# A change to a kernel

A Trainium2 kernel in raw Bass. Each change is traced through the code before it is run; then its result is given, and at the end why.

## The inputs

From the reference program:

~~~python
D_MODEL = 1024
BATCH = 1
SEQ = 512
DEPTH = 2
DEC_BATCH = 1
DEC_SEQ = 32
PAST_LEN = 128
CHUNK = 64
Q_BLOCK = 128
N_A_LAYERS = DEPTH // 2
N_B_LAYERS = DEPTH - N_A_LAYERS
SB_HEAD_DIM = 64
SB_HEADS = D_MODEL // SB_HEAD_DIM
SB_WIDTH = SB_HEADS * SB_HEAD_DIM
MLA_NOPE = 128
MLA_ROPE = 64
MLA_V = 128
MLA_QK = MLA_NOPE + MLA_ROPE
MLA_HEADS = D_MODEL // MLA_V
MLA_WIDTH = MLA_HEADS * MLA_V
KV_LORA = D_MODEL // 2
Q_LORA = D_MODEL // 2
ROPE_THETA = 10000.0
EPS = 1e-6
NEG_BIG = -1e30
kernel_name = "sb_mla_yoco_stream_step"
_drawn_inputs = setup_inputs
def setup_inputs(seed: int = 0) -> dict:
    key = jax.random.key(seed)
    ks = iter(jax.random.split(key, 32))
    def nrm(shape, scale=1.0):
        return jax.random.normal(next(ks), shape, jnp.float32) * scale
    def gain(shape):
        return 1.0 + 0.1 * nrm(shape)
    d = D_MODEL
    return {
        "x_prompt": nrm((BATCH, SEQ, d)),
        "x_sample": nrm((DEC_BATCH, DEC_SEQ, d)),
        "cache_sb_k": nrm((N_A_LAYERS, DEC_BATCH, PAST_LEN, SB_HEADS, SB_HEAD_DIM)),
        "cache_sb_v": nrm((N_A_LAYERS, DEC_BATCH, PAST_LEN, SB_HEADS, SB_HEAD_DIM)),
        "cache_mla_latent": nrm((DEC_BATCH, PAST_LEN, KV_LORA)),
        "cache_mla_kpe": nrm((DEC_BATCH, PAST_LEN, MLA_ROPE)),
        "g_pre_a": gain((N_A_LAYERS, d)),
        "w_in_a": nrm((N_A_LAYERS, d, 4 * SB_WIDTH), d ** -0.5),
        "g_q_a": gain((N_A_LAYERS, SB_HEAD_DIM)),
        "g_k_a": gain((N_A_LAYERS, SB_HEAD_DIM)),
        "w_o_a": nrm((N_A_LAYERS, SB_WIDTH, d), SB_WIDTH ** -0.5),
        "g_kv": gain((d,)),
        "w_kv_a": nrm((d, KV_LORA + MLA_ROPE), d ** -0.5),
        "g_kv_a": gain((KV_LORA,)),
        "g_kpe": gain((MLA_ROPE,)),
        "w_kv_b": nrm((KV_LORA, MLA_HEADS * (MLA_NOPE + MLA_V)), KV_LORA ** -0.5),
        "g_knope": gain((MLA_NOPE,)),
        "g_pre_b": gain((N_B_LAYERS, d)),
        "w_in_b": nrm((N_B_LAYERS, d, Q_LORA + MLA_WIDTH), d ** -0.5),
        "g_qa": gain((N_B_LAYERS, Q_LORA)),
        "w_q_b": nrm((N_B_LAYERS, Q_LORA, MLA_HEADS * MLA_QK), Q_LORA ** -0.5),
        "g_qn": gain((N_B_LAYERS, MLA_NOPE)),
        "g_qp": gain((N_B_LAYERS, MLA_ROPE)),
        "w_o_b": nrm((N_B_LAYERS, MLA_WIDTH, d), MLA_WIDTH ** -0.5),
        "g_final": gain((d,)),
    }
def setup_inputs(seed=0):
    import zlib
    import numpy as np
    out = dict(_drawn_inputs(seed))
    spreads = {}
    factors = {'g_q_a': 3.416, 'g_knope': 8.0, 'g_pre_b': 5.516, 'g_qa': 8.0, 'g_qn': 8.0, 'g_qp': 8.0}
    for name, (base, spread) in spreads.items():
        noise = np.random.default_rng([zlib.crc32(name.encode()), seed]).standard_normal(out[name].shape)
        drawn = base * np.exp(spread * noise) if base else spread * noise
        out[name] = __import__('jax').numpy.asarray(drawn.astype(out[name].dtype))
    for name, factor in factors.items():
        out[name] = (out[name] * factor).astype(out[name].dtype)
    return out
~~~

## The kernel

This version passes the check below. Parts that the changes do not touch are left out, as marked.

~~~python
from contextlib import ExitStack
import numpy as np
import concourse.bass as bass
from concourse import mybir
F32 = mybir.dt.float32
F32R = mybir.dt.float32r
BF16 = mybir.dt.bfloat16
ALU = mybir.AluOpType
ACT = mybir.ActivationFunctionType
AX = mybir.AxisListType
P = 128
D = 1024
KD = D // P
SEQ, SMP, PAST = 512, 32, 128
NT = SEQ // P
TT = NT + 1
TOK = SEQ + SMP
HALF = TOK // 2
FLAT = KD * TOK + P - SMP
HD = 64
NP = D // P
# ... lines 22 to 24 left out
NH = 8
MP = NH // 2
NOPE, ROPE, VD = 128, 64, 128
# ... lines 28 to 30 left out
LT = TT + 1
KEYS = TOK + PAST
SKEY = SMP + PAST
EPS = 1e-6
BIG = -1e30
G_OA, G_LAT, G_KPE, G_QA, G_GATE, G_D, G_OB = NP, NP + 2, NP + 3, NP + 4, NP + 5, NP + 7, NP + 7 + MP
# ... lines 37 to 39 left out
PIECES = 4
COLS = {g: KD * 512 for g in range(G_OB + 2)}
COLS[G_LAT], COLS[G_KPE] = KD * LA, KD * LB
for _g in range(G_D, G_OB):
    COLS[_g] = KL * WD
# ... lines 45 to 63 left out
CD = TT + LT
CHUNKS = [(w, t) for t in range(LT) for w in "QK" if (w, t) != ("Q", TT)]
CHUNK_D = {s: n for n, s in enumerate(CHUNKS)}
TURN = {"Q": "X", "K": "Y"}
STEP_D = [("Q", 0), ("P", 5), ("N", 0), ("K", 0), ("S", 0), ("N", 1), ("R", 0), ("Q", 1), ("X", 0), ("S", 1),
          ("N", 2), ("Y", 0), ("R", 1), ("T", 0), ("K", 1), ("S", 2), ("N", 3), ("W", 0), ("R", 2), ("O", 0),
          ("T", 1), ("Q", 2), ("S", 3), ("X", 1), ("N", 4), ("R", 3), ("K", 2), ("Y", 1), ("Q", 3), ("T", 2),
          ("S", 4), ("N", 5), ("W", 1), ("R", 4), ("T", 3), ("X", 2), ("S", 5), ("N", 6), ("R", 5), ("T", 4),
          ("K", 3), ("N", 7), ("Y", 2), ("S", 6), ("W", 2), ("R", 6), ("O", 1), ("T", 5), ("X", 3), ("Q", 4),
          ("S", 7), ("R", 7), ("N", 8), ("T", 6), ("K", 4), ("Y", 3), ("N", 9), ("W", 3), ("S", 8), ("R", 8),
          ("T", 7), ("K", 5), ("X", 4), ("N", 10), ("T", 8), ("Y", 4), ("O", 2)]
FILL_D = []
for _j, _chunk in enumerate(CHUNKS):
    FILL_D.append(_chunk)
    if _j:
        FILL_D.append(("N", _j - 1))
    if _j in (2, 4, 6, 8):
        FILL_D.append(("W", (_j - 2) // 2))
    if _j > 2:
# ... lines 83 to 93 stand in the diff
def order_d(p):
    return FILL_D if p < 0 else STEP_D if p + 1 < MP else LAST_D
def rope_tables():
    half = ROPE // 2
    inv = np.float32(10000.0) ** (-np.arange(half, dtype=np.float32) / np.float32(half))
    pos = np.zeros(TT * P, np.float32)
    pos[:SEQ] = np.arange(SEQ)
    pos[SEQ:TOK] = PAST + np.arange(SMP)
# ... lines 102 to 104 left out
def build(nc, a, out, scratch):
# ... lines 106 to 116 left out
    y_p, y_s, k_p, v_p, lat_p, kpe_p, k_s, v_s, lat_s, kpe_s = out
# ... lines 118 to 121 left out
    with ExitStack() as ctx:
        base = (nc.sbuf_base + 63) // 64 * 64
        arena = nc.sbuf_usable_end - base
# ... lines 125 to 133 left out
        def keep(name, shape, dt=F32):
            return place(name, shape, dt)[0]
        def alias(name, shape, off, dt=F32):
            return place(name, shape, dt, off)
# ... lines 138 to 144 left out
        g_col = keep("g_col", [P, 3, KD])
        o_rope = at[0]
        o_rope = at[0]
        cos_t = keep("cos_t", [P, TT, ROPE // 2])
        sin_t = keep("sin_t", [P, TT, ROPE])
        hs, o = alias("hs", [P, KD, SMP], o_rope)
        g_s, _ = alias("g_s", [P, 2, HD], o)
        neg_half = keep("neg_half", [P, 4])
        lat_ss = keep("lat_ss", [P, 2 * TT, 3])
        lat_ms = keep("lat_ms", [P, 2 * TT, 2])
        lat_r = keep("lat_r", [P, 2 * TT, 2])
        sq_pe = keep("sq_pe", [P, ROPE])
        pe_tmp = keep("pe_tmp", [P, 3, ROPE])
        ssq = keep("ssq", [P, 2, 4])
        msq = keep("msq", [P, 2, 4])
        rstd = keep("rstd", [P, 2, 4])
# ... lines 161 to 166 stand in the diff
        raw = keep("raw", [P, KD * 512])
        whi = [keep(f"whi{s}", [P, KD * 512], F32R) for s in range(2)]
        wlo = [keep(f"wlo{s}", [P, KD * 512], F32R) for s in range(2)]
        o_ht = at[0]
        ht = [keep(f"ht{s}", [P, FLAT], F32R) for s in ("hi", "lo")]
        o_gt = at[0]
        gt = [keep(f"gt{s}", [P, FLAT], F32R) for s in ("hi", "lo")]
        o_s = at[0]
        x_in, _ = alias("x_in", [P, TT, D], o_gt)
        qkt, o = alias("qkt", [P, 2, 2, SEQ], o_s)
# ... lines 177 to 220 left out
        sg = sg_flat[:, :].rearrange("p (h t) -> p h t", h=NH)
        q2t, o = alias("q2t", [P, 2, 3, TOK], o_ht)
        k2t, o = alias("k2t", [P, 2, 2, KEYS], o)
        o_k2t = o
        wt2, o = alias("wt2", [P, NT, SEQ], o)
# ... lines 226 to 232 left out
        prob, o = alias("prob", [P, 2, SEQ], o)
        ghi, o = alias("ghi", [P, FLAT], o_gt, F32R)
        assert o <= o_sg
        glo, o = alias("glo", [P, FLAT], o_s, F32R)
        g_fin, _ = alias("g_fin", [P, D], o)
# ... lines 238 to 243 stand in the diff
        PRJ, SCR, TRB, OUT, XB = bank[0:2], bank[2:4], bank[4:6], bank[6], bank[7]
        def sem(name):
            return ctx.enter_context(nc.semaphore(name))
        s_hi = sem("s_hi")
        s_lo = sem("s_lo")
        s_lo_dve = sem("s_lo_dve")
        s_raw = [sem(f"s_raw{j}") for j in range(PIECES)]
# ... lines 251 to 268 left out
        s_latn = sem("s_latn")
        s_kper = sem("s_kper")
        s_latout = sem("s_latout")
        s_proj2 = sem("s_proj2")
        s_proj = sem("s_proj")
        s_od2 = sem("s_od2")
        s_x2in = [sem(f"s_x2in{i}") for i in range(TT)]
        s_gfin = sem("s_gfin")
        s_yn = sem("s_yn")
        s_yout = sem("s_yout")
# ... lines 279 to 305 left out
        s_yprod = sem("s_yprod")
# ... lines 307 to 318 left out
        s_xev2 = sem("s_xev2")
# ... lines 320 to 326 left out
        s_zeros_e = sem("s_zeros_e")
        s_go_hi = sem("s_go_hi")
        s_go_lo = sem("s_go_lo")
        s_ysum = sem("s_ysum")
        s_row_ss = sem("s_row_ss")
# ... lines 332 to 335 left out
        s_lat_ss = sem("s_lat_ss")
        s_sqk = sem("s_sqk")
        s_sum2 = sem("s_sum2")
        s_mean2 = sem("s_mean2")
# ... lines 340 to 345 stand in the diff
        s_rs = sem("s_rs")
        s_lat_ms = sem("s_lat_ms")
        s_lat_r = sem("s_lat_r")
        s_rs2 = sem("s_rs2")
# ... lines 350 to 352 left out
        def begun(v):
            return not isinstance(v, int) or v > 0
        def chunk_bank(q, par, c):
            return (PRJ + TRB)[c % 4] if q == 0 else PRJ[(par + c) % 2]
        def raw_count(g):
            return 32 * (g + 1)
# ... lines 359 to 363 left out
        def three(eng, dst, pairs, ready=None):
            n = len(pairs)
            for k, (st, mv) in enumerate(pairs):
# ... lines 367 to 370 left out
                mm = eng.matmul(dst, st[1], mv[0], start=False, stop=(k == n - 1))
# ... lines 372 to 374 left out
        def _(sp):
            def load_group(g, piece, js=range(PIECES)):
                for j in js:
                    if not isinstance(g, int) or g:
# ... lines 379 to 382 left out
                        sp.wait_ge(s_hi, PIECES * (g - 1) + split)
                        sp.wait_ge(s_lo, PIECES * (g - 1) + split)
# ... lines 385 to 401 left out
            def load_late(g, js=range(PIECES)):
                if g < NP:
                    load_pair(g, js)
                elif g < G_LAT:
                    load_cols(g, w_oa, (g - G_OA) * 512, 512, js)
                elif g == G_LAT:
                    load_cols(g, w_kva, 0, LA, js)
                elif g == G_KPE:
                    load_cols(g, w_kva, LA, LB)
                elif g == G_QA:
                    load_cols(g, w_inb, 0, 512)
                elif g < G_D:
                    load_cols(g, w_inb, (g - G_GATE + 1) * 512, 512)
                elif g < G_OB:
                    load_heads(g - G_D)
                elif g < G_OB + 2:
                    load_cols(g, w_ob, (g - G_OB) * 512, 512)
# ... lines 419 to 490 left out
            for dst, src in [(cos_t[:, :, :], a["rope_cos"].rearrange("(t p) d -> p t d", p=P)),
                             (sin_t[:, :, :], a["rope_sin"].rearrange("(t p) d -> p t d", p=P))]:
                sp.dma_start(dst, src).then_inc(s_rope_d, 16)
            sp.dma_start(g_lat[:, :], a["g_kv_a"].rearrange("(a n) -> a n", a=1).to_broadcast([P, KV])).then_inc(s_rows_g, 16)
            sp.dma_start(g_qar[:, :], a["g_qa"].to_broadcast([P, KV])).then_inc(s_rows_g, 16)
            load_late(G_KPE)
            for i, t in enumerate(ORDER):
                n = P if t < NT else SMP
                sp.wait_ge(s_x2sum, TT + i + 1)
                sp.dma_start(scratch[t * P:t * P + n, :], x2[0:n, t, :]).then_inc(s_x2out, 16)
# ... lines 501 to 505 left out
            load_late(G_QA)
            for i, t in enumerate(ORDER):
                n = P if t < NT else SMP
                sp.wait_ge(s_latn, i + 1)
                sp.wait_ge(s_kper, i + 1)
                lo_, ko_ = (lat_p, kpe_p) if t < NT else (lat_s, kpe_s)
# ... lines 512 to 532 stand in the diff
                pe.wait_ge(s_hi, PIECES * (g + 1))
                pe.wait_ge(s_lo, PIECES * (g + 1))
            def piece(g, kn=KD):
                def ready(k):
                    if k * PIECES % kn == 0:
                        pe.wait_ge(s_hi, PIECES * g + k * PIECES // kn + 1)
                        pe.wait_ge(s_lo, PIECES * g + k * PIECES // kn + 1)
                        if isinstance(g, int) and g == 0:
                            pe.wait_ge(s_lo_dve, k * PIECES // kn + 1)
                return ready
            def sample_k(k):
                for j in range(3):
                    mm = pe.matmul(XB[j * SMP:(j + 1) * SMP, 0:P], hs[:, k, :],
                                   raw[:, k * 512 + j * P:k * 512 + (j + 1) * P], start=(k == 0), stop=(k == KD - 1),
                                   skip_group_check=True)
                if k % 2:
                    mm.then_inc(s_smp, 1)
            def sample_a(g, xq, n):
                pe.wait_ge(s_xev, XA * xq + n)
                for j in range(PIECES):
                    pe.wait_ge(s_raw[j], raw_count(g))
# ... lines 554 to 556 left out
            def proj_a(q, par, c):
                ready = piece(q) if c == 0 else None
                if c == 0 and isinstance(q, int) and q == 0:
                    def ready(k):
                        if k == KD - 2:
                            turn_x(2)
                        if k % 2 == 0:
                            pe.wait_ge(s_raw[k // 2], raw_count(0))
# ... lines 565 to 575 left out
                mm = three(pe, b[:, 0:3 * P], [
# ... lines 577 to 579 left out
            def gate_a(q, par, j):
# ... lines 581 to 585 left out
                mm = three(pe, b[:, 0:HALF], [
# ... lines 587 to 589 left out
            def xpose_a(q, par, t):
# ... lines 591 to 602 left out
                for m in range(2):
                    mm = pe.transpose(XB[:, m * P:(m + 1) * P], qkn[:, t, m, :], ident[:, :])
# ... lines 605 to 623 left out
            def turn_a(p, par, u):
# ... lines 625 to 629 left out
                for j, o in enumerate(offs):
                    mm = pe.transpose(TRB[ub][:, j * P:(j + 1) * P], wgt[:, ub, o:o + P], ident[:, :])
                mm.then_inc(s_tr, 1)
            def out_a(p, par, o):
# ... lines 634 to 636 left out
                if o == 0:
                    pe.wait_ge(s_vcd[par], 8 * (p - par) + 16)
                    for h in range(2):
# ... lines 640 to 642 left out
                        mm = pe.matmul(OUT[r, 0:SMP], smpn[2 * SMP:3 * SMP, par, r], wts[2 * SMP:3 * SMP, 1, c],
# ... lines 644 to 795 left out
            def qa_turn(t):
                pe.wait_ge(s_lat_lo, LT + t)
                pe.wait_ge(s_latn, TT + t + 1)
                for k in range(KL):
                    mm = pe.transpose(bank[4][:, k * P:(k + 1) * P], qan[:, k * P:(k + 1) * P], ident[:, :])
# ... lines 801 to 851 left out
            def turn_qk(q, what, t):
# ... lines 853 to 860 left out
                for m in range(n):
                    mm = pe.transpose(XB[:, m * P:(m + 1) * P], src[:, t % 2, m * P:(m + 1) * P], ident[:, :])
                mm.then_inc(s_xp2, 1)
            def score_d(p, par, u):
# ... lines 865 to 867 left out
                if u == 0:
                    pe.wait_ge(s_xev2, CD * (p + 1))
                b = SCR[ub]
                if u == 0:
                    for h in range(2):
# ... lines 873 to 875 left out
                        mm = pe.matmul(b[o, 0:SKEY], q2t[r, par, 2, SEQ:TOK], kpet[r, SEQ:KEYS],
                                       start=False, stop=True)
                    mm.then_inc(s_score2, 1)
# ... lines 879 to 885 left out
                pe.matmul(b[:, i * P:(i + 1) * P], ident_b[:, :], chunk_mask[:, :], start=False, stop=True,
                          skip_group_check=True).then_inc(s_score2, 1)
            def turn_d(p, par, u):
# ... lines 889 to 893 left out
                for j, o in enumerate(offs):
                    mm = pe.transpose(TRB[ub][:, j * P:(j + 1) * P], prob[:, ub, o:o + P], ident[:, :])
                mm.then_inc(s_tr2, 1)
            def out_d(p, par, o):
                if begun(3 * p + o):
                    pe.wait_ge(s_od2, 3 * p + o)
                pe.wait_ge(s_wtev2, UA * p + (1 if o == 0 else 1 + NT * o))
                if o == 0:
                    pe.wait_ge(s_act2, CD * (p + 1))
                    for h in range(2):
                        c = slice(h * SMP, (h + 1) * SMP)
                        pe.matmul(OUT[:, c], v2[0:SMP, par, h, NT, :], wts2[0:SMP, 0, c], start=True, stop=False)
                        mm = pe.matmul(OUT[:, c], v2[:, par, h, TT, :], wts2[:, 1, c], start=False, stop=True)
                    mm.then_inc(s_av2, 1)
                    return
                for j in range(NT):
                    mm = pe.matmul(OUT[:, j * P:SEQ], v2[:, par, o - 1, j, :], wt2[:, j, j * P:SEQ],
# ... lines 911 to 929 stand in the diff
                        if not ahead:
                            continue
                        if what == "Q":
                            query_d(p + 1, 1 - par, n)
                        elif what == "K":
                            keyval_d(p + 1, 1 - par, n)
                        elif what in "XY":
                            turn_qk(p + 1, what, n)
                    elif att:
# ... lines 939 to 945 stand in the diff
                            turn_d(p, par, n)
                        elif what == "O":
                            out_d(p, par, n)
            step_d(-1, 1, att=False)
            pe.wait_ge(s_zeros_d, 3)
            pe.wait_ge(s_masks, 7)
# ... lines 952 to 971 stand in the diff
            if g <= G_KPE:
                return s_yprod, TT * (1 + g - G_LAT)
            if g == G_QA:
                return s_lata, TT
            if g <= G_GATE:
                return s_latm, TT
            if g == G_GATE + 1:
                return s_latm, 2 * TT
            return s_proj, CA * NP + NH * (g - G_D + 1)
        def last_reader_d(h):
            if isinstance(h, int) and h < 0:
                return last_reader(G_D + 1)
            return s_proj2, CD * (h + 1)
        def gt_pair(t, p):
            return t[:, bass.ds(p * TOK, TOK)]
# ... lines 987 to 989 left out
        def _(act):
            def split_piece(g, j, slot, cols):
                n = cols // PIECES
                act.wait_ge(s_raw[j], raw_count(g))
                c = slice(j * n, (j + 1) * n)
                nc.scalar.activation(whi[slot][:, c], raw[:, c], ACT.Copy).then_inc(s_hi, 1)
# ... lines 996 to 1001 left out
            def square_x(t):
                n = P if t < NT else SMP
                act.wait_ge(s_x_in[t], 16)
                if begun(XSEQ.index(t)):
                    act.wait_ge(s_row_ss, XSEQ.index(t))
                nc.scalar.activation(dump_x[0:n, :], x_in[0:n, t, :], ACT.Square,
                                     accum_out=row_ss[0:n, 0, t:t + 1]).then_inc(s_row_ss, 1)
            def x_hi(t):
                n = P if t < NT else SMP
                i = XSEQ.index(t)
                for j in range(2):
                    act.wait_ge(s_xt, 2 * i + j + 1)
                    for k in range(KD // 2):
                        K = j * KD // 2 + k
                        last = nc.scalar.activation(ht[0][:, K * TOK + t * P:K * TOK + t * P + n],
# ... lines 1017 to 1166 left out
            def x2_hi(i):
                t = ORDER[i]
                n = P if t < NT else SMP
                for j in range(2):
                    act.wait_ge(s_ct, 2 * i + j + 1)
                    for k in range(KD // 2):
                        K = j * KD // 2 + k
                        src = bank[4 + 2 * (i % 2) + j][:, k * P:k * P + n]
                        for m, dst in ((1, gt[0]), (2, ht[0])):
                            last = nc.scalar.activation(dst[:, K * TOK + t * P:K * TOK + t * P + n], src, ACT.Copy,
# ... lines 1177 to 1205 left out
            for i in range(TT):
# ... lines 1207 to 1215 left out
                nc.scalar.activation(sq_pe[:, :], b[:, KV - LA:LB], ACT.Square,
                                     accum_out=lat_ss[:, i, 1:2]).then_inc(s_lat_ss, 1)
# ... lines 1218 to 1221 left out
            for t in range(TT):
                act.wait_ge(s_latm, TT + t + 1)
                act.wait_ge(s_lat_ss, TT + t)
                nc.scalar.activation(sqc[:, :], QAB[t % 2][:, :], ACT.Square,
                                     accum_out=lat_ss[:, TT + t, 0:1]).then_inc(s_lat_ss, 1)
# ... lines 1227 to 1243 left out
            def chunk_d(q, par, what, t):
# ... lines 1245 to 1253 left out
                nc.scalar.activation(sqd[:, 0:2 * NOPE].rearrange("p (h d) -> p h d", h=2), kv[:, :, 0, :],
                                     ACT.Square).then_inc(s_sqk, 1)
# ... lines 1256 to 1258 left out
                nc.scalar.activation(v2[:, par, :, t, :], kv[:, :, 1, :], ACT.Copy).then_inc(s_act2, 1)
            def xev_d(q, par, what, t):
                c = CHUNK_D["Q" if what == "X" else "K", t]
                act.wait_ge(s_xp2, CD * q + c + 1)
                if what == "X":
                    n = P if t < NT else SMP
                    nc.scalar.activation(q2t[:, par, :, t * P:t * P + n],
                                         XB[:, 0:3 * P].rearrange("p (m c) -> p m c", m=3)[:, :, 0:n],
                                         ACT.Copy).then_inc(s_xev2, 1)
                else:
                    c0, n = [(t * P, P), (SEQ, SMP), (TOK, P)][max(0, t - NT + 1)]
                    nc.scalar.activation(k2t[:, par, :, c0:c0 + n],
                                         XB[:, 0:2 * P].rearrange("p (m c) -> p m c", m=2)[:, :, 0:n],
                                         ACT.Copy).then_inc(s_xev2, 1)
            def exp_d(p, par, u):
# ... lines 1274 to 1278 left out
                nc.scalar.activation(prob[0:r, ub, 0:n], SCR[ub][0:r, 0:n], ACT.Exp, bias=neg_max[0:r, ub:ub + 1],
                                     accum_out=p_sum[0:r, ub:ub + 1]).then_inc(s_expd, 1)
            def wtev_d(p, par, u):
                ub = (par + u) % 2
                act.wait_ge(s_tr2, UA * p + u + 1)
                if u == 0:
                    if begun(3 * p - 2):
                        act.wait_ge(s_av2, 3 * p - 2)
                    nc.scalar.activation(wts2[:, :, :],
                                         TRB[ub][:, 0:2 * P].rearrange("p (j c) -> p j c", j=2)[:, :, 0:2 * SMP],
                                         ACT.Copy).then_inc(s_wtev2, 1)
                    return
                h, i = UNIT_D[u]
                if i == NT - 1:
                    if begun(3 * p + 2 * h):
                        act.wait_ge(s_av2, 3 * p + 2 * h)
                nc.scalar.activation(wt2[:, 0:i + 1, i * P:(i + 1) * P],
# ... lines 1296 to 1302 stand in the diff
                        if not ahead:
                            continue
                        if what in "QK":
                            chunk_d(p + 1, 1 - par, what, n)
                        elif what in "XY":
                            xev_d(p + 1, 1 - par, what, n)
                    elif what == "W":
# ... lines 1310 to 1313 left out
                        split_piece(g, n, g % 2, COLS[g])
                    elif att:
                        if what == "P":
                            xev_d(p, par, "Y", n)
                        elif what == "S":
                            exp_d(p, par, n)
                        elif what == "H":
                            act.wait_ge(s_proj2, CD * MP)
                            act.wait_ge(s_od2, 3 * (MP - 1) + (2 if n == KD - 2 else 0))
                            gated_hi(n)
                        elif what == "T":
                            wtev_d(p, par, n)
            act.wait_ge(s_latout, 32 * TT)
            step_d(-1, 1, att=False)
            for p in range(MP):
# ... lines 1329 to 1340 stand in the diff
                n = cols // PIECES
                c = slice(j * n, (j + 1) * n)
                pool.wait_ge(s_hi, PIECES * g + j + 1)
                nc.gpsimd.tensor_tensor(wlo[slot][:, c], raw[:, c], whi[slot][:, c].bitcast(F32),
                                        ALU.subtract).then_inc(s_lo, 1)
            def split_group(g):
# ... lines 1347 to 1349 left out
                for j in range(PIECES):
                    split_piece(g, j, g % 2, COLS[g])
            def rms_rows(phase, t):
                n = SMP if t == (0 if phase == 1 else NT) else P
                k = TT * phase + (XSEQ.index(t) if phase == 0 else t)
                pool.wait_ge(s_row_ss, k + 1)
                nc.gpsimd.tensor_scalar(row_ms[0:n, phase, t:t + 1], row_ss[0:n, phase, t:t + 1], 1.0 / D, EPS,
                                        ALU.mult, ALU.add).then_inc(s_row_ms, 1)
                pool.wait_ge(s_row_ms, k + 1)
                nc.gpsimd.tensor_tensor(row_r[0:n, phase, t:t + 1], row_ms[0:n, phase, t:t + 1],
                                        neg_half[0:n, 0:1], ALU.pow).then_inc(s_row_r, 1)
            nc.gpsimd.memset(neg_half[:, :], -0.5).then_inc(s_masks, 1)
            nc.gpsimd.memset(ident[:, :], 0.0).then_inc(s_pad, 1)
            pool.wait_ge(s_pad, 1)
            nc.gpsimd.affine_select(out=ident[:, :], in_=ident[:, :], compare_op=ALU.not_equal, fill=1.0,
                                    base=0, pattern=[[-1, P]], channel_multiplier=1).then_inc(s_masks, 1)
            nc.gpsimd.memset(ht[0][:, KD * TOK:FLAT].bitcast(F32), 0.0).then_inc(s_pad, 1)
            nc.gpsimd.memset(ht[1][:, KD * TOK:FLAT].bitcast(F32), 0.0).then_inc(s_pad, 1)
# ... lines 1368 to 1373 left out
            for j in range(PIECES):
                c = slice(j * 2 * 512, j * 2 * 512 + POOL_SHARE)
                pool.wait_ge(s_hi, j + 1)
                nc.gpsimd.tensor_tensor(wlo[0][:, c], raw[:, c], whi[0][:, c].bitcast(F32),
                                        ALU.subtract).then_inc(s_lo, 1)
# ... lines 1379 to 1386 left out
            nc.gpsimd.affine_select(out=seen[:, SEQ - P:SEQ], in_=seen[:, SEQ - P:SEQ], compare_op=ALU.is_gt, fill=1.0,
                                    base=0, pattern=[[-1, P]], channel_multiplier=1).then_inc(s_masks, 1)
            for h in range(2):
                r = slice(h * SMP, (h + 1) * SMP)
                pool.wait_ge(s_masks, 4 + h)
                nc.gpsimd.affine_select(out=seen_s[r, PAST:SKEY], in_=seen_s[r, PAST:SKEY], compare_op=ALU.is_gt,
                                        fill=1.0, base=0, pattern=[[-1, SMP]],
                                        channel_multiplier=1).then_inc(s_masks, 1)
# ... lines 1395 to 1431 left out
            def rms_lat(n):
# ... lines 1433 to 1440 left out
                if n < TT:
                    nc.gpsimd.tensor_scalar(lat_ms[:, n, 1:2], lat_ss[:, n, 1:2], 1.0 / ROPE, EPS,
                                            ALU.mult, ALU.add).then_inc(s_lat_ms, 1)
                    w = 2
                pool.wait_ge(s_lat_ms, 2 * (n + 1) if n < TT else TT + n + 1)
                nc.gpsimd.tensor_tensor(lat_r[:, n, 0:w], lat_ms[:, n, 0:w], neg_half[:, 0:w],
                                        ALU.pow).then_inc(s_lat_r, 1)
# ... lines 1448 to 1457 left out
            for m in range(2):
                pool.wait_ge(s_latm, TT)
                nc.gpsimd.memset(qat[m][:, KL * TOK:QFLAT].bitcast(F32), 0.0).then_inc(s_zeros_d, 1)
# ... lines 1461 to 1471 left out
            def rms_d(q, par, what, t):
# ... lines 1473 to 1475 left out
                pool.wait_ge(s_mean2, CD * q + c + 1)
                nc.gpsimd.tensor_tensor(rstd[:, sl, 0:w], msq[:, sl, 0:w], neg_half[:, 0:w],
                                        ALU.pow).then_inc(s_rs2, 1)
            def step_d(p, par, ahead=True):
                for what, n in order_d(p):
                    if what in "QK" and ahead:
                        rms_d(p + 1, 1 - par, what, n)
# ... lines 1483 to 1493 stand in the diff
            def norm_x(t):
                n = P if t < NT else SMP
                dve.wait_ge(s_row_r, XSEQ.index(t) + 1)
                v.tensor_scalar(x_in[0:n, t, :], x_in[0:n, t, :], row_r[0:n, 0, t:t + 1], None,
                                ALU.mult).then_inc(s_xn, 1)
            def x_lo(t):
                n = P if t < NT else SMP
                i = XSEQ.index(t)
                for j in range(2):
                    dve.wait_ge(s_xt_hi, 2 * i + j + 1)
                    for k in range(KD // 2):
                        K = j * KD // 2 + k
                        c = slice(K * TOK + t * P, K * TOK + t * P + n)
                        if t == NT:
                            hs_k = v.tensor_scalar(hs[:, K, :], XTB[i % 2][j][:, k * P:k * P + n], g_col[:, 0, K:K + 1],
                                                   None, ALU.mult)
                        last = v.scalar_tensor_tensor(out=ht[1][:, c], in0=XTB[i % 2][j][:, k * P:k * P + n],
                                                      scalar=g_col[:, 0, K:K + 1], in1=ht[0][:, c].bitcast(F32),
                                                      op0=ALU.mult, op1=ALU.subtract)
                    last.then_inc(s_xt_lo, 1)
                if t == NT:
                    hs_k.then_inc(s_hs, 1)
            def w_lo(j):
                c = slice(j * 2 * 512 + POOL_SHARE, (j + 1) * 2 * 512)
                dve.wait_ge(s_hi, j + 1)
                v.tensor_tensor(wlo[0][:, c], raw[:, c], whi[0][:, c].bitcast(F32),
                                ALU.subtract).then_inc(s_lo_dve, 1)
# ... lines 1521 to 1531 left out
            v.memset(left[:, :, SEQ:SEQ + 1], 1.0).then_inc(s_gscale, 1)
            dve.wait_ge(s_const_d, 16 * 12)
            v.tensor_scalar(g_qk[:, 0, :, :], g_qk[:, 0, :, :], HD ** -0.5, None, ALU.mult).then_inc(s_gscale, 1)
            v.tensor_scalar(g_q[:, :], g_q[:, :], QK ** -0.5, None, ALU.mult).then_inc(s_gscale, 1)
# ... lines 1536 to 1539 left out
            def split_piece(g, j, slot, cols):
                n = cols // PIECES
                c = slice(j * n, (j + 1) * n)
                dve.wait_ge(s_hi, PIECES * g + j + 1)
                v.tensor_tensor(wlo[slot][:, c], raw[:, c], whi[slot][:, c].bitcast(F32),
                                ALU.subtract).then_inc(s_lo, 1)
# ... lines 1546 to 1587 left out
            def sample_norm(g, par):
# ... lines 1589 to 1594 left out
                for h in range(2):
                    last = v.scalar_tensor_tensor(out=smpn[r, par, h * HD:(h + 1) * HD], in0=smpr[r, h * HD:(h + 1) * HD],
# ... lines 1597 to 1770 left out
            def norm_d(q, par, what, t):
# ... lines 1772 to 1779 left out
                if what == "K":
                    for h in range(2):
                        last = v.scalar_tensor_tensor(out=kn2[:, t % 2, h * NOPE:(h + 1) * NOPE],
# ... lines 1783 to 1787 left out
                for h in range(2):
                    last = v.scalar_tensor_tensor(out=pe_tmp2[:, 0, h * ROPE:(h + 1) * ROPE],
                                                  in0=b[:, h * QK + NOPE:(h + 1) * QK], scalar=rstd[:, sl, 2 + h:3 + h],
                                                  in1=g_q[:, NOPE:QK], op0=ALU.mult, op1=ALU.mult)
                last.then_inc(s_rope2, 1)
                for h in range(2):
                    last = v.scalar_tensor_tensor(out=qn2[:, t % 2, h * NOPE:(h + 1) * NOPE],
                                                  in0=b[:, h * QK:h * QK + NOPE], scalar=rstd[:, sl, h:h + 1],
                                                  in1=g_q[:, 0:NOPE], op0=ALU.mult, op1=ALU.mult)
                last.then_inc(s_dve2, 1)
                dve.wait_ge(s_rope2, n3 + 1)
                v.tensor_tensor(pe_tmp2[:, 1, :].rearrange("p (h d) -> p h d", h=4),
                                pe_tmp2[:, 0, :].rearrange("p (h d) -> p h d", h=4),
                                cos_t[:, t, :].unsqueeze(1).to_broadcast([P, 4, ROPE // 2]),
                                ALU.mult).then_inc(s_rope2, 1)
                swapped = pe_tmp2[:, 0, :].rearrange("p (h s d) -> p h s d", h=2, s=2)[:, :, ::-1, :]
                v.tensor_tensor(pe_tmp2[:, 2, :].rearrange("p (h s d) -> p h s d", h=2, s=2), swapped,
                                sin_t[:, t, :].rearrange("p (s d) -> p s d", s=2).unsqueeze(1)
                                .to_broadcast([P, 2, 2, ROPE // 2]), ALU.mult).then_inc(s_rope2, 1)
                dve.wait_ge(s_rope2, n3 + 3)
                v.tensor_tensor(qn2[:, t % 2, 2 * NOPE:WQ], pe_tmp2[:, 1, :], pe_tmp2[:, 2, :],
                                ALU.add).then_inc(s_nrm2, 1)
# ... lines 1810 to 1817 left out
            def scale_d(p, par, u):
# ... lines 1819 to 1822 left out
                v.tensor_scalar(prob[0:r, ub, 0:n], prob[0:r, ub, 0:n], p_inv[0:r, ub:ub + 1], None,
                                ALU.mult).then_inc(s_scaled, 1)
            def gate_out_d(p, o):
                dve.wait_ge(s_av2, 3 * p + o + 1)
                if o == 0:
                    heads = sg[:, 2 * p:2 * p + 2, SEQ:TOK]
                    v.tensor_tensor(heads, OUT[:, 0:2 * SMP].rearrange("p (h c) -> p h c", h=2), heads,
                                    ALU.mult).then_inc(s_od2, 1)
                    return
# ... lines 1832 to 1840 stand in the diff
                        g = p + G_D + 2
                        if n == 0:
                            sem, count = last_reader_d(p)
                            dve.wait_ge(sem, count)
                        split_piece(g, n, g % 2, COLS[g])
# ... lines 1846 to 1849 left out
                    elif what == "S" and att:
                        max_d(p, par, n)
                    elif what == "R" and att:
                        scale_d(p, par, n)
                    elif what == "H":
                        gated_lo(n)
                    elif what == "O" and att:
                        gate_out_d(p, n)
            dve.wait_ge(s_lo, PIECES * (G_D + 1))
            step_d(-1, 1, att=False)
# ... lines 1860 to 1882 stand in the diff
_OUTS = [(1, SEQ, D), (1, SMP, D), (1, 1, SEQ, 16, HD), (1, 1, SEQ, 16, HD), (1, SEQ, KV), (1, SEQ, ROPE),
         (1, 1, SMP, 16, HD), (1, 1, SMP, 16, HD), (1, SMP, KV), (1, SMP, ROPE)]
def kernel(**inputs):
    import concourse.bacc as bacc
# ... lines 1887 to 1893 left out
    scratch = nc.dram_tensor("x2_scratch", (TT * P, D), F32, kind="Internal").ap()
    build(nc, a, out, scratch)
    r = run_bass_kernel_spmd(nc, [arrays], core_ids=[0])
    return tuple(r.results[0][f"out_{i}"] for i in range(len(_OUTS)))
~~~

## The check

Each version is built for the chip and then run in the instruction-level simulator with its race detector on. The run must end, and the outputs must be finite and agree with the reference within bounds. A version can fail by a data race, a semaphore race, a deadlock, NaN or inf, wrong values, a read of memory that it has not written, or a refusal by the build. The simulator fills memory that was never written with NaN and refuses most reads of bytes that still belong to an earlier tile.

## Change 1, to the kernel above

~~~diff
--- before.py
+++ after.py
@@ -83,11 +83,11 @@
         FILL_D.append((TURN[CHUNKS[_j - 3][0]], CHUNKS[_j - 3][1]))
 FILL_D += [("N", CD - 1)] + [(TURN[CHUNKS[_j][0]], CHUNKS[_j][1]) for _j in (CD - 3, CD - 2)]
 LAST_D = [("P", TT),
-          ("S", 0), ("R", 0), ("H", 0), ("W", 0), ("S", 1), ("R", 1), ("H", 1), ("T", 0), ("S", 2), ("R", 2),
-          ("E", 0), ("H", 2), ("W", 1), ("T", 1), ("O", 0), ("S", 3), ("R", 3), ("E", 1), ("H", 3), ("T", 2),
-          ("S", 4), ("R", 4), ("E", 2), ("F", 0), ("H", 4), ("W", 2), ("T", 3), ("S", 5), ("R", 5), ("E", 3),
-          ("F", 1), ("H", 5), ("T", 4), ("S", 6), ("R", 6), ("O", 1), ("E", 4), ("W", 3), ("T", 5), ("S", 7),
-          ("R", 7), ("E", 5), ("F", 2), ("T", 6), ("S", 8), ("R", 8), ("F", 3), ("T", 7), ("H", 6), ("F", 4),
+          ("S", 0), ("R", 0), ("H", 0), ("S", 1), ("R", 1), ("H", 1), ("T", 0), ("S", 2), ("R", 2),
+          ("E", 0), ("H", 2), ("T", 1), ("O", 0), ("S", 3), ("R", 3), ("E", 1), ("H", 3), ("T", 2), ("U", 0),
+          ("S", 4), ("R", 4), ("E", 2), ("F", 0), ("H", 4), ("T", 3), ("S", 5), ("R", 5), ("E", 3),
+          ("F", 1), ("H", 5), ("T", 4), ("S", 6), ("R", 6), ("O", 1), ("E", 4), ("T", 5), ("S", 7),
+          ("R", 7), ("E", 5), ("F", 2), ("T", 6), ("S", 8), ("R", 8), ("W", 0), ("F", 3), ("T", 7), ("H", 6), ("F", 4),
           ("F", 5), ("T", 8), ("E", 6), ("F", 6), ("O", 2)]
 MX = sum(w == "X" for w, _ in PE_A[:PE_A.index(("M", 0))])
 AHEAD = {"C", "M", "G", "X", "Z", "Q", "K", "Y", "N"}
@@ -161,6 +161,8 @@
         row_ss = keep("row_ss", [P, 3, TT])
         row_ms = keep("row_ms", [P, 3, TT])
         row_r = keep("row_r", [P, 3, TT])
+        end_ms = keep("end_ms", [P, 8])
+        half_ms, smp_ss, smp_ms, smp_r = end_ms[:, 0:NT], end_ms[:, 4:5], end_ms[:, 5:6], end_ms[:, 6:7]
         neg_max = keep("neg_max", [P, 2])
         p_sum = keep("p_sum", [P, 2])
         p_inv = keep("p_inv", [P, 2])
@@ -238,6 +240,9 @@
         x2e, o = alias("x2e", [P, TT, D], o_ht)
         assert o <= o_k2t
         dump2, o = alias("dump2", [P, D], o)
+        same = alias("same", [P, P], arena - 512)[0]
+        ys = alias("ys", [P, 2, P], arena - 1536)[0]
+        g_ys = alias("g_ys", [P, 2, P], arena - 2560)[0]
         bank = [ctx.enter_context(nc.psum_tensor(f"bank{b}", [P, 512], F32)) for b in range(8)]
         XTB = [(bank[4], bank[5]), (bank[2], bank[3])]
         LAB, QAB = [bank[2], bank[0], bank[1]], [bank[1], bank[0]]
@@ -340,6 +345,17 @@
         s_rope2 = sem("s_rope2")
         s_mean = sem("s_mean")
         s_negmax = sem("s_negmax")
+        s_same = sem("s_same")
+        s_ys_d = sem("s_ys_d")
+        s_ys_prod = sem("s_ys_prod")
+        s_ys_sum = sem("s_ys_sum")
+        s_ys_ss = sem("s_ys_ss")
+        s_ys_fold = sem("s_ys_fold")
+        s_ys_ms = sem("s_ys_ms")
+        s_ys_r = sem("s_ys_r")
+        s_ys_n = sem("s_ys_n")
+        s_half_ss = sem("s_half_ss")
+        s_half_ms = sem("s_half_ms")
         s_row_ms = sem("s_row_ms")
         s_row_r = sem("s_row_r")
         s_zeros_m = sem("s_zeros_m")
@@ -512,21 +528,32 @@
                 r0 = t * P if t < NT else 0
                 sp.dma_start(lo_[0, r0:r0 + n, :], lat[0:n, t, :]).then_inc(s_latout, 16)
                 sp.dma_start(ko_[0, r0:r0 + n, :], kpe[0:n, t, 0:ROPE]).then_inc(s_latout, 16)
-            for g in range(G_GATE, G_OB + 2):
+            for g in range(G_GATE, G_OB + 1):
                 load_late(g)
             sp.wait_ge(s_proj2, CD * MP)
             sp.dma_start(g_fin[:, :], a["g_final"].rearrange("(a n) -> a n", a=1).to_broadcast([P, D])).then_inc(s_gfin, 16)
+            g_by_group = a["g_final"].rearrange("(a h j c) -> a h j c", a=1, h=2, j=4)
+            for j in range(4):
+                r = slice(j * SMP, (j + 1) * SMP)
+                sp.dma_start(g_ys[r, :, :], g_by_group[:, :, j, :].to_broadcast([SMP, 2, P])).then_inc(s_ys_d, 16)
+                sp.dma_start(ys[r, :, :], scratch[SEQ:TOK, :].rearrange("t (h j c) -> t h j c", h=2, j=4)[:, :, j, :]
+                             ).then_inc(s_ys_d, 16)
+            sp.wait_ge(s_ys_prod, 1)
+            load_late(G_OB + 1)
             sp.wait_ge(s_score2, UA * MP)
             sp.wait_ge(s_latout, 32 * TT)
-            for t in range(TT):
-                n = P if t < NT else SMP
-                sp.dma_start(x2e[0:n, t, :], scratch[t * P:t * P + n, :]).then_inc(s_x2in[t], 16)
-            for t in range(TT):
-                n = P if t < NT else SMP
-                sp.wait_ge(s_yn, t + 1)
-                dst = y_p[0, t * P:t * P + n, :] if t < NT else y_s[0]
-                sp.dma_start(dst, x2e[0:n, t, :]).then_inc(s_yout, 16)
-            sp.wait_ge(s_yout, 16 * TT)
+            for t in range(NT):
+                sp.dma_start(x2e[:, t, :], scratch[t * P:(t + 1) * P, :]).then_inc(s_x2in[t], 16)
+            y_by_group = y_s[0].rearrange("t (h j c) -> t h j c", h=2, j=4)
+            sp.wait_ge(s_ys_n, 1)
+            for j in range(4):
+                sp.dma_start(y_by_group[:, :, j, :], ys[j * SMP:(j + 1) * SMP, :, :]).then_inc(s_yout, 16)
+            for t in range(NT):
+                for nh in range(2):
+                    c = slice(nh * 512, (nh + 1) * 512)
+                    sp.wait_ge(s_yn, 2 * t + nh + 1)
+                    sp.dma_start(y_p[0, t * P:(t + 1) * P, c], x2e[:, t, c]).then_inc(s_yout, 16)
+            sp.wait_ge(s_yout, 16 * (4 + 2 * NT))
         @block.tensor
         def _(pe):
             def weights(g):
@@ -911,19 +938,31 @@
                                    start=(j == 0), stop=(j == NT - 1))
                 mm.then_inc(s_av2, 1)
             def last_product(t, nh, k):
-                if t < 2:
+                if nh == 0:
                     pe.wait_ge(s_go_hi, k + 1)
                     pe.wait_ge(s_go_lo, k + 1)
-                    piece(G_OB + nh)(k)
-                if t == 0 and k == 0:
+                if t == 0 and nh == 0:
+                    piece(G_OB)(k)
+                if t == 0 and nh == 0 and k == 0:
                     pe.wait_ge(s_act2, CD * MP)
                     pe.wait_ge(s_dve2, CD * MP)
-                b = bank[(2 * t + nh) % 4][:, :]
+                b = bank[t][:, :]
                 st = [acol(ghi, k, t), acol(glo, k, t)]
                 mv = [wcol(G_OB + nh, m, k, 0, 512, 512) for m in range(2)]
                 pe.matmul(b, st[0], mv[0], start=(k == 0), stop=False)
                 pe.matmul(b, st[0], mv[1], start=False, stop=False)
                 return pe.matmul(b, st[1], mv[0], start=False, stop=(k == KD - 1))
+            def last_sample(nh):
+                for j in range(PIECES):
+                    pe.wait_ge(s_raw[j], raw_count(G_OB + nh))
+                pe.wait_ge(s_xev2, CD * MP)
+                pe.wait_ge(s_od2, 3 * (MP - 1) + 1)
+                for k in range(KD):
+                    for j in range(4):
+                        mm = pe.matmul(XB[j * SMP:(j + 1) * SMP, nh * P:(nh + 1) * P], sg[:, k, SEQ:TOK],
+                                       raw[:, k * 512 + j * P:k * 512 + (j + 1) * P], start=(k == 0), stop=(k == KD - 1),
+                                       skip_group_check=True)
+                mm.then_inc(s_ys_prod, 1)
             def step_d(p, par, att=True, ahead=True):
                 for what, n in order_d(p):
                     if what in AHEAD:
@@ -939,7 +978,9 @@
                         if what == "P":
                             turn_qk(p, "Y", n)
                         elif what in "EF":
-                            last_product(0, "EF".index(what), n)
+                            last_product("EF".index(what), 0, n)
+                        elif what == "U":
+                            last_sample(0)
                         elif what == "S":
                             score_d(p, par, n)
                         elif what == "T":
@@ -952,20 +993,26 @@
             pe.wait_ge(s_dve_c, CA * NP + 2 * NH)
             for p in range(MP):
                 step_d(p, p % 2, ahead=p + 1 < MP)
-            weights(G_OB)
-            weights(G_OB + 1)
-            pe.wait_ge(s_zeros_e, 2)
             pe.wait_ge(s_expd, UA * MP)
             for k in range(KD - 1):
-                last_product(1, 0, k)
-            for t in range(TT):
-                for nh in range(2):
-                    n = 2 * t + nh
-                    if begun(n - 3):
-                        pe.wait_ge(s_ysum, n - 3)
-                    for k in range(KD - 1 if n < 3 else 0, KD):
-                        mm = last_product(t, nh, k)
-                    mm.then_inc(s_yprod, 1)
+                last_product(2, 0, k)
+            for t in range(3):
+                last_product(t, 0, KD - 1).then_inc(s_yprod, 1)
+            for k in range(KD):
+                mm = last_product(3, 0, k)
+            mm.then_inc(s_yprod, 1)
+            last_sample(1)
+            weights(G_OB + 1)
+            for t in range(NT):
+                pe.wait_ge(s_ysum, t + 1)
+                for k in range(KD):
+                    mm = last_product(t, 1, k)
+                mm.then_inc(s_yprod, 1)
+                if t == 0:
+                    pe.wait_ge(s_same, 8)
+                    pe.wait_ge(s_ys_ss, 1)
+                    pe.matmul(XB[:, 2 * P:2 * P + 1], same[:, :], smp_ss[:, :], start=True,
+                              stop=True).then_inc(s_ys_fold, 1)
         def last_reader(g):
             if not isinstance(g, int) or g < G_LAT:
                 return s_proj, CA * (g - 1)
@@ -1296,7 +1343,7 @@
                                      TRB[ub][:, 0:(i + 1) * P].rearrange("p (j c) -> p j c", j=i + 1),
                                      ACT.Copy).then_inc(s_wtev2, 1)
             def gated_hi(K):
-                nc.scalar.activation(ghi[:, K * TOK:(K + 1) * TOK], sg[:, K, :], ACT.Copy).then_inc(s_go_hi, 1)
+                nc.scalar.activation(ghi[:, K * TOK:K * TOK + SEQ], sg[:, K, 0:SEQ], ACT.Copy).then_inc(s_go_hi, 1)
             def step_d(p, par, att=True, ahead=True):
                 for what, n in order_d(p):
                     if what in AHEAD:
@@ -1329,12 +1376,22 @@
                 step_d(p, p % 2, ahead=p + 1 < MP)
             act.wait_ge(s_od2, 3 * MP)
             gated_hi(KD - 1)
-            for t in range(TT):
-                n = P if t < NT else SMP
-                act.wait_ge(s_ysum, 2 * (t + 1))
-                act.wait_ge(s_row_ss, 2 * TT + t)
-                nc.scalar.activation(dump2[0:n, :], x2e[0:n, t, :], ACT.Square,
-                                     accum_out=row_ss[0:n, 2, t:t + 1]).then_inc(s_row_ss, 1)
+            for j in range(1, PIECES):
+                split_piece(G_OB + 1, j, (G_OB + 1) % 2, COLS[G_OB + 1])
+            def square_y(t, nh):
+                act.wait_ge(s_ysum, NT * nh + t + 1)
+                n = NT * nh + t
+                if n:
+                    act.wait_ge(s_half_ss, n)
+                nc.scalar.activation(dump2[:, 0:512], x2e[:, t, nh * 512:(nh + 1) * 512], ACT.Square,
+                                     accum_out=row_ss[:, 1 + nh, t:t + 1]).then_inc(s_half_ss, 1)
+            for t in range(NT):
+                square_y(t, 0)
+            act.wait_ge(s_ys_sum, 2)
+            nc.scalar.activation(dump2[:, 512:512 + 2 * P], ys[:, :, :].rearrange("p h c -> p (h c)"), ACT.Square,
+                                 accum_out=smp_ss[:, :]).then_inc(s_ys_ss, 1)
+            for t in range(NT):
+                square_y(t, 1)
         @block.gpsimd
         def _(pool):
             def split_piece(g, j, slot, cols):
@@ -1483,11 +1540,31 @@
             step_d(-1, 1)
             for p in range(MP):
                 step_d(p, p % 2, ahead=p + 1 < MP)
-            pool.wait_ge(s_proj2, CD * MP)
-            nc.gpsimd.memset(ghi[:, KD * TOK:FLAT].bitcast(F32), 0.0).then_inc(s_zeros_e, 1)
-            nc.gpsimd.memset(glo[:, KD * TOK:FLAT].bitcast(F32), 0.0).then_inc(s_zeros_e, 1)
-            for t in range(TT):
-                rms_rows(2, t)
+            pool.wait_ge(s_latn, 2 * TT)
+            nc.gpsimd.memset(same[:, :], 0.0).then_inc(s_same, 1)
+            for i in range(7):
+                pool.wait_ge(s_same, i + 1)
+                nc.gpsimd.affine_select(out=same[:, :], in_=same[:, :], compare_op=ALU.not_equal, fill=1.0,
+                                        base=(i - 3) * SMP, pattern=[[-1, P]], channel_multiplier=1).then_inc(s_same, 1)
+            def first_half(t):
+                pool.wait_ge(s_half_ss, t + 1)
+                nc.gpsimd.tensor_scalar(half_ms[:, t:t + 1], row_ss[:, 1, t:t + 1], 1.0 / D, EPS, ALU.mult,
+                                        ALU.add).then_inc(s_half_ms, 1)
+            def second_half(t):
+                pool.wait_ge(s_half_ss, NT + t + 1)
+                pool.wait_ge(s_half_ms, NT + t)
+                nc.gpsimd.tensor_scalar(row_ms[:, 2, t:t + 1], row_ss[:, 2, t:t + 1], 1.0 / D, half_ms[:, t:t + 1],
+                                        ALU.mult, ALU.add).then_inc(s_half_ms, 1)
+                pool.wait_ge(s_half_ms, NT + t + 1)
+                nc.gpsimd.tensor_tensor(row_r[:, 2, t:t + 1], row_ms[:, 2, t:t + 1], neg_half[:, 0:1],
+                                        ALU.pow).then_inc(s_row_r, 1)
+            for t in range(NT):
+                first_half(t)
+            second_half(0)
+            pool.wait_ge(s_ys_ms, 1)
+            nc.gpsimd.tensor_tensor(smp_r[:, :], smp_ms[:, :], neg_half[:, 0:1], ALU.pow).then_inc(s_ys_r, 1)
+            for t in range(1, NT):
+                second_half(t)
         @block.vector
         def _(dve):
             v = nc.vector
@@ -1832,9 +1909,9 @@
                 head = sg[:, 2 * p + o - 1, 0:SEQ]
                 v.tensor_tensor(head, OUT[:, 0:SEQ], head, ALU.mult).then_inc(s_od2, 1)
             def gated_lo(K):
-                c = slice(K * TOK, (K + 1) * TOK)
+                c = slice(K * TOK, K * TOK + SEQ)
                 dve.wait_ge(s_go_hi, K + 1)
-                v.tensor_tensor(glo[:, c], sg[:, K, :], ghi[:, c].bitcast(F32), ALU.subtract).then_inc(s_go_lo, 1)
+                v.tensor_tensor(glo[:, c], sg[:, K, 0:SEQ], ghi[:, c].bitcast(F32), ALU.subtract).then_inc(s_go_lo, 1)
             def step_d(p, par, att=True, ahead=True):
                 for what, n in order_d(p):
                     if what == "W":
@@ -1860,23 +1937,40 @@
             for p in range(MP):
                 step_d(p, p % 2, ahead=p + 1 < MP)
             gated_lo(KD - 1)
+            for j in range(1, PIECES):
+                split_piece(G_OB + 1, j, (G_OB + 1) % 2, COLS[G_OB + 1])
+            def add_y(t, nh):
+                c = slice(nh * 512, (nh + 1) * 512)
+                dve.wait_ge(s_yprod, 2 * TT + NT * nh + t + 1)
+                v.tensor_tensor(x2e[:, t, c], bank[t][:, :], x2e[:, t, c], ALU.add).then_inc(s_ysum, 1)
             def norm_y(t):
-                n = P if t < NT else SMP
                 dve.wait_ge(s_row_r, 2 * TT + t + 1)
-                v.scalar_tensor_tensor(out=x2e[0:n, t, :], in0=x2e[0:n, t, :], scalar=row_r[0:n, 2, t:t + 1],
-                                       in1=g_fin[0:n, :], op0=ALU.mult, op1=ALU.mult).then_inc(s_yn, 1)
-            dve.wait_ge(s_gfin, 16)
-            for t in range(TT):
-                n = P if t < NT else SMP
-                dve.wait_ge(s_x2in[t], 16)
                 for nh in range(2):
                     c = slice(nh * 512, (nh + 1) * 512)
-                    m = 2 * t + nh
-                    dve.wait_ge(s_yprod, 2 * TT + m + 1)
-                    v.tensor_tensor(x2e[0:n, t, c], bank[m % 4][0:n, :], x2e[0:n, t, c], ALU.add).then_inc(s_ysum, 1)
-                if t:
-                    norm_y(t - 1)
-            norm_y(TT - 1)
+                    v.scalar_tensor_tensor(out=x2e[:, t, c], in0=x2e[:, t, c], scalar=row_r[:, 2, t:t + 1],
+                                           in1=g_fin[:, c], op0=ALU.mult, op1=ALU.mult).then_inc(s_yn, 1)
+            def add_sample(nh):
+                dve.wait_ge(s_ys_prod, nh + 1)
+                v.tensor_tensor(ys[:, nh, :], XB[:, nh * P:(nh + 1) * P], ys[:, nh, :], ALU.add).then_inc(s_ys_sum, 1)
+            dve.wait_ge(s_gfin, 16)
+            dve.wait_ge(s_ys_d, 16 * 8)
+            add_sample(0)
+            for t in range(NT):
+                dve.wait_ge(s_x2in[t], 16)
+                add_y(t, 0)
+            add_sample(1)
+            add_y(0, 1)
+            dve.wait_ge(s_ys_fold, 1)
+            v.tensor_scalar(smp_ms[:, :], XB[:, 2 * P:2 * P + 1], 1.0 / D, EPS, ALU.mult, ALU.add).then_inc(s_ys_ms, 1)
+            norm_y(0)
+            dve.wait_ge(s_ys_r, 1)
+            for nh in range(2):
+                last = v.scalar_tensor_tensor(out=ys[:, nh, :], in0=ys[:, nh, :], scalar=smp_r[:, 0:1],
+                                              in1=g_ys[:, nh, :], op0=ALU.mult, op1=ALU.mult)
+            last.then_inc(s_ys_n, 1)
+            for t in range(1, NT):
+                add_y(t, 1)
+                norm_y(t)
 _INS = ["x_prompt", "x_sample", "cache_sb_k", "cache_sb_v", "cache_mla_latent", "cache_mla_kpe", "g_pre_a",
         "w_in_a", "g_q_a", "g_k_a", "w_o_a", "g_kv", "w_kv_a", "g_kv_a", "g_kpe", "w_kv_b", "g_knope", "g_pre_b",
         "w_in_b", "g_qa", "w_q_b", "g_qn", "g_qp", "w_o_b", "g_final"]
~~~

### Trace

1. Hunks in order.
- LAST_D keeps one W (piece 0) and gains ("U", 0).
- `end_ms` [P,8] is added, with views `half_ms`, `smp_ss`, `smp_ms` and `smp_r`.
- `same`, `ys` and `g_ys` alias the last 2560 bytes of the arena, and eleven semaphores are added.
- SP defers group 20 behind `s_ys_prod`, loads the sample rows folded by column group, and stores halves.
- PE: `last_product` uses `bank[t]`; `last_sample` writes XB (bank 7); a fold matmul writes XB column 256.
- ACT, Pool and DVE: gating covers 512 columns, pieces 1..3 move after the loop, and norms split into halves plus a sample path.

2. Constants: NT=4, TT=5, KD=8, CD=11, MP=4, G_OB=19. UA is taken as 1+2·4=9, consistent with S 0..8. The remaining W at p=3 gives g=3+15+2=20. ACT and DVE run pieces 1..3 later in equal order, so `s_hi` and `s_lo` for group 20 reach 84.
Slot 20%2=0 last held group 18, and DVE waits `last_reader_d(3)` = `s_proj2` 44 at n=0. ACT's own guard stands in omitted lines.

3. Can U deadlock? `last_sample(0)` waits `s_raw[j]` ≥ 32·20=640, `s_xev2` ≥ 44 and `s_od2` ≥ 10. Group 19 is split during p=2, so it was loaded earlier. The "P" evacuation opens LAST_D, and DVE's O 0 precedes what U needs.
SP then meets `sp.wait_ge(s_ys_prod, 1)` before group 20, which protects raw from being overwritten during U. ACT reaches W 0 after S 8 and T 6; PE passes U without needing W. No cycle appears.

4. Sample layout. `XB[j*SMP:(j+1)*SMP, nh*P:(nh+1)*P]` receives weight columns nh·512+j·128+c. The views `"t (h j c) -> t h j c"` with h=2, j=4 use the same split for `ys`, `g_ys` and y_s. Each j is its own 32-partition quadrant, so four interleaved starts clear separate bits, as the Trainium skill's PSUM page describes zero regions. The second call clears bits of nh=0 columns but not data, and nothing accumulates there again.

5. Removed pad. `acol(g,k,t)` is now called with t at most 3, so rows end at K·544+512. `gated_hi` and `gated_lo` write exactly 0:SEQ. The sample columns and tail of `ghi`/`glo` have no reader, so the removed memsets and the `s_zeros_e` wait lose nothing.

6. Main products. E uses bank 0 and F bank 1, as before; each F k follows E k, which performed the `piece(G_OB)` wait. Banks 2 and 3 were SCR; `pe.wait_ge(s_expd, UA * MP)` puts their use after every exp. k=0..6 of t=2 is followed by k=7 for t=0..2, then all of t=3: four `s_yprod` increments.
The earlier total is 10, per `TT * (1 + g - G_LAT)` at G_KPE. DVE waits 11..14, then 15..18 for nh=1. PE waits `s_ysum` t+1 before reusing bank t.

7. End loop by hand. DVE: add_sample(0); add_y(0..3,0), `s_ysum`=4; add_sample(1) at `s_ys_prod` 2; add_y(0,1) at `s_yprod` 15. PE after that product waits `s_ys_ss` 1; ACT gives it after four first squares and `s_ys_sum` 2, both available. The fold then lets DVE form `smp_ms`.
Pool's second_half(0) needs `s_half_ss` 5 and `s_half_ms` 4; ACT supplies the fifth square after `s_ysum` 5. norm_y(0) waits `s_row_r` 11. Pool's wait on `s_ys_ms` follows an increment DVE made before norm_y(0). The last trip has add_y(3,1) at 18 and norm_y(3) at `s_row_r` 14. SP ends at 16·(4+8)=192. It drains.

8. Arithmetic. `same` takes one memset and seven selects with bases -96..96, giving ones where p-q is a multiple of 32, count 8. The fold therefore sums the four groups of a token. `second_half` forms ss1/D+EPS+ss2/D. `smp_ss` is a separate word of `end_ms` from the Pool's words.

9. Do the tail aliases hit live data? Pool waits `s_latn` 10 and SP waits `s_proj2` 44; the former owners' layout is left out, so overlap cannot be decided. The scratch read order also rests on omitted `s_x2out` waits. `dump2` starts at o_ht+20480 and runs slightly past k2t into wt2; its writes follow `s_ysum`, after every out_d.

10. Is XB safe between the two sample calls? DVE runs `gated_lo(7)`, three splits, then add_sample(0), which reads `XB[:, 0:P]`. PE runs the nh=0 products, then `last_sample(1)`, which writes `XB[.., P:2P]` in the same bank and quadrants.
PE's waits before it include `s_expd`, `s_go_hi`/`s_go_lo` ≤ 8, `piece(G_OB)`, `s_raw` for group 20, `s_xev2` and `s_od2` 10. `s_go_lo` 8 precedes add_sample(0) in DVE order. SP's load of group 20 waits `s_ys_prod`, an increment by PE. The first `s_ysum` wait comes only after `last_sample(1)` and `weights(G_OB + 1)`.

11. So no printed wait orders the DVE read of bank 7 before the PE write of bank 7. The columns are disjoint, but the Trainium skill's PSUM page says a different address in the same bank and quadrant still collides, and that guarding is by bank. Roughly 33 products of 512 columns separate `s_go_lo` 8 from `last_sample(1)`, against three splits on DVE, so the usual timing keeps them apart; that is distance, not order.

12. Other pairs on bank 7 hold: add_sample(1) waits `s_ys_prod` 2, the fold waits `s_ys_ss` after both adds, and DVE's read of column 256 waits `s_ys_fold`.

13. Weighing: counts, space reuse and values trace cleanly where printed. The one open place is add_sample(0) against `last_sample(1)` on XB, unordered on the bank though bytes differ. A detector that judges PSUM by bank would report it; one that judges by bytes would let the version pass. The forecast is a bank race, held with moderate confidence.

Verdict before the run: it fails with a data race (chance of passing: 45 in 100).

### Result

The version was refused by the build.

~~~text
AssertionError: SBUF tensor same_144 offset=228856 not aligned to 32
  line 1989, in kernel: build(nc, a, out, scratch)
  line 243, in build: same = alias("same", [P, P], arena - 512)[0]
  line 137, in alias: return place(name, shape, dt, off)
  line 133, in place: return nc.alloc_sbuf_tensor_at(name, shape, dt, offset=base + o), o + size
~~~

## Trying a fix

The message refuses `same_144` at offset 228856, which leaves 24 when divided by 32. `alias` passes `base + o`, and `base` is a multiple of 64, so the odd part comes from `arena - 512`. Adding 512 back gives `nc.sbuf_usable_end` as 229368, also 24 past a multiple of 32. The change's new tail placements set this off: `ys` would stand at 227832 and `g_ys` at 226808, each again 24 past such a multiple, so both carry the same slip. A repair can measure all three from an end rounded down to 32 relative to the aligned `base`. Rounding only for these tail aliases keeps their spacing of 512, 1024 and 1024 bytes, keeps them inside SBUF, and leaves `arena` as the left-out lines may use it.

~~~diff
--- before.py
+++ after.py
@@ -241,7 +241,8 @@
         assert o <= o_k2t
         dump2, o = alias("dump2", [P, D], o)
-        same = alias("same", [P, P], arena - 512)[0]
-        ys = alias("ys", [P, 2, P], arena - 1536)[0]
-        g_ys = alias("g_ys", [P, 2, P], arena - 2560)[0]
+        tail = arena // 32 * 32
+        same = alias("same", [P, P], tail - 512)[0]
+        ys = alias("ys", [P, 2, P], tail - 1536)[0]
+        g_ys = alias("g_ys", [P, 2, P], tail - 2560)[0]
         bank = [ctx.enter_context(nc.psum_tensor(f"bank{b}", [P, 512], F32)) for b in range(8)]
         XTB = [(bank[4], bank[5]), (bank[2], bank[3])]
~~~

The three offsets become 228832, 227808 and 226784, all multiples of 32, so the build should accept them. They reach 24 bytes lower than before, into tensors whose left-out layout cannot be checked here. The refusal also hid the run: `add_sample(0)` against `last_sample(1)` on bank 7 remains unordered, though on disjoint columns, and a bank-wise detector may report it. Passing is somewhat more likely than not. Chance of passing: 60 in 100.

The patched version failed with a data race.

~~~text
PsumBankConflict: PSUM bank conflict (core 0): PE WRITE(bank7) and the earlier DVE READ(bank7) both use PSUM bank 7, partitions 0-31, and nothing orders them: the earlier instruction is DVE instruction #1082 and engine PE is only synchronized with DVE instructions through #1078. Two engines may not access one 2048-byte PSUM bank within the same 32-partition quadrant at the same time, reads included and whether or not their bytes overlap (here partitions 0-127 on DVE and 0-31 on PE): the bank is one single-ported RAM per partition and the hardware does not arbitrate. On trn2 the NEFF runs to completion and NRT reports TRAINIUM_NC_ERROR_TYPE_PSUM_COLLISION (NRT_EXEC_COMPLETED_WITH_ERR, code 1004), a colliding read can return corrupted data and a colliding Activation or DVE write is mostly dropped; measured for every pairing of a PE write, an Activation read or write and a DVE read or write in one block, clean across quadrants and across banks. Order the two with a semaphore wait, or put them on different banks. (neuron-cc's scheduler fences such pairs, in a pass concourse does not run;
~~~

### A second try, on top of the first

The alignment fault is gone, and the fault that it hid now shows; step 11 found it. The PE write of bank 7 is the start of `last_sample(1)`. DVE instruction #1082 fits `add_sample(0)`: `gated_lo(KD - 1)` at #1078, the three `split_piece` calls at #1079 to #1081, then the read of `XB[:, 0:P]`. PE knows DVE only through #1078, the `s_go_lo` count of 8, because neither `s_raw` nor the old `s_xev2` and `s_od2` counts reach further. The message ends cut, after its facts. A repair can order that read before the write. `add_sample(0)` already gives the first count of `s_ys_sum`, so PE can wait for it just before `last_sample(1)`. The fold and the later read of column 256 on bank 7 already have such waits.

~~~diff
--- before.py
+++ after.py
@@ -1003,4 +1003,5 @@
                 mm = last_product(3, 0, k)
             mm.then_inc(s_yprod, 1)
+            pe.wait_ge(s_ys_sum, 1)
             last_sample(1)
             weights(G_OB + 1)
~~~

The wait puts the DVE read before every PE write of the second call. It closes no cycle: `add_sample(0)` needs `s_gfin`, `s_ys_d`, `s_ys_prod` 1 and the group 20 splits, none of which depends on later PE work. The second `s_ys_sum` increment follows `s_ys_prod` 2, so it is ordered after the new wait. What stays open is the tail aliases against left-out tensors and the late loads. Chance of passing: 79 in 100.

The patched version passed the check.

The run confirms that the rounded tail and the new wait together pass the check; the patched version was not run on a chip. The patch cures both faults. The wait is no stronger than the bank needs; it gives up the overlap of `last_sample(1)` with `add_sample(0)`, and the tail gives up 24 bytes. Rounding `arena` at its own line was another place to mend the alignment.

## Why change 1 failed

The build's message gives the deciding rule: an SBUF tensor starts at a multiple of 32 bytes. Before the change the printed aliases started at `at[0]` values or at the end of the alias before them, and none of them was measured down from the unrounded end.

The run behind that refusal showed a second fault. Two engines that touch one PSUM bank in one 32-partition quadrant must be ordered, reads included, whichever columns they use. Before the change the last products went round banks 0 to 3, each reuse of a bank in the last loop behind an `s_ysum` wait, and bank 7 had no part in them.

On a chip. The build refuses this version, so no program exists and nothing reaches a chip.

The trace in hindsight. Step 9 left out the deciding question. It took up "Do the tail aliases hit live data?" and considered only overlap and ordering, never whether `arena - 512` is a legal start address. Step 1 rightly recorded the aliases as "the last 2560 bytes of the arena", but did not ask where that arena ends. The printed `(nc.sbuf_base + 63) // 64 * 64` rounds only the lower end; `nc.sbuf_usable_end` is not rounded, and subtracting a multiple of 32 keeps its remainder.

Steps 10 and 11 named a different fault, on bank 7, and they hold: once the build accepted the offsets, the check reported that pair. It judges PSUM by bank, which settles what step 13 left open. The patched version orders the pair with `pe.wait_ge(s_ys_sum, 1)`.

Step 13 called the bank 7 pair "the one open place", while the printed start `arena - 512` was open too. Its forecast of a bank race was therefore right about a fault of this version but missed the refusal by the build that came first.

To carry over. When a change places an SBUF tensor at an explicit offset, such as one measured down from the end of an arena, check the absolute start address against the builder's 32-byte alignment; a rounded base does not align an unrounded end. A refusal by the build clears nothing behind it, so a race already found in the trace still has to be mended.
